# A change to a kernel

A Trainium2 kernel in raw Bass. Each change is traced through the code before it is run; then its result is given, and at the end why.

## The inputs

From the reference program:

~~~python
D_MODEL = 1024
BATCH = 1
SEQ = 128
DEPTH = 1
DEC_BATCH = 1
DEC_SEQ = 512
PAST_LEN = 128
GRID_W = 64
CHUNK = 128
GMLP_WIDTH = 1024
GMLP_GROUPS = 8
GMLP_GROUP_DIM = GMLP_WIDTH // GMLP_GROUPS
SSD_INNER = 2 * D_MODEL
SSD_HEADDIM = 64
SSD_HEADS = SSD_INNER // SSD_HEADDIM
SSD_GROUPS = 4
SSD_HPG = SSD_HEADS // SSD_GROUPS
SSD_STATE = 128
SSD_CONV = 5
SSD_CONV_CH = SSD_INNER + 2 * SSD_GROUPS * SSD_STATE
N_EXPERTS = 16
N_EXPERT_GROUPS = 4
EXPERTS_PER_GROUP = N_EXPERTS // N_EXPERT_GROUPS
TOP_K = 2
D_EXPERT = 512
N_MOD = 6
EPS = 1e-6
IN_PROJ_DIM = 2 * D_MODEL + 2 * GMLP_WIDTH + SSD_INNER + SSD_CONV_CH + 2 * SSD_HEADS
IN_SPLITS = (
    D_MODEL,
    2 * D_MODEL,
    2 * D_MODEL + GMLP_WIDTH,
    2 * D_MODEL + 2 * GMLP_WIDTH,
    2 * D_MODEL + 2 * GMLP_WIDTH + SSD_INNER,
    2 * D_MODEL + 2 * GMLP_WIDTH + SSD_INNER + SSD_CONV_CH,
    2 * D_MODEL + 2 * GMLP_WIDTH + SSD_INNER + SSD_CONV_CH + SSD_HEADS,
)
~~~

The reference program's inputs, by name, type and shape:

~~~text
x_prompt: float32 [1, 128, 1024]
x_sample: float32 [1, 512, 1024]
state_ssd: float32 [1, 1, 2, 32, 64, 128]
c: float32 [1, 1024]
c_ctx: float32 [1024]
w_mod: float32 [1, 1024, 6144]
b_mod: float32 [1, 6144]
norm1_w: float32 [1, 1024]
w_in: float32 [1, 1024, 9280]
gmlp_norm_w: float32 [1, 1024]
gmlp_ws: float32 [1, 8, 128, 128]
gmlp_bs: float32 [1, 8, 128]
conv_w: float32 [1, 5, 3072]
conv_b: float32 [1, 3072]
dt_bias: float32 [1, 2, 32]
a_log: float32 [1, 2, 32]
d_skip: float32 [1, 32]
ssd_norm_w: float32 [1, 2048]
w_branch_a: float32 [1, 1024, 1024]
w_branch_b: float32 [1, 2048, 1024]
w_out: float32 [1, 1024, 1024]
norm2_w: float32 [1, 1024]
router_w: float32 [1024, 16]
router_bias: float32 [16]
w_gate_e: float32 [1, 16, 1024, 512]
w_up_e: float32 [1, 16, 1024, 512]
w_down_e: float32 [1, 16, 512, 1024]
final_norm_w: float32 [1024]
~~~

## The kernel

This version passes the check below. Parts that the changes do not touch are left out, as marked.

~~~python
import concourse.bass as bass
from concourse import mybir
from contextlib import ExitStack
F32 = mybir.dt.float32
F32R = mybir.dt.float32r
BF16 = mybir.dt.bfloat16
I32 = mybir.dt.int32
U32 = mybir.dt.uint32
ALU = mybir.AluOpType
ACT = mybir.ActivationFunctionType
AX = mybir.AxisListType
P = 128
D = 1024
KD = D // P
NC = 5
T = NC * P
LAT = T - P
HALF = T // 2
G = 4
# ... lines 20 to 22 left out
GW = HPG * HD
INNER = G * GW
KI = INNER // P
NE = 16
NG = 4
FE = 512
EPS = 1e-6
TAPS = 5
UNIT = 2048
UC = 256
NMB = 26
BIG = 1.0e30
O_H = 0
O_X = 10240
O_BC = 20480
O_TMP = 28160
O_MG = 33280
O_RAW = 38400
O_HL = 42496
O_K = 50688
ARENA = 52992
REGIONS = (O_H, O_X, O_BC, O_TMP, O_MG, O_RAW, O_HL, O_K)
KOFF = dict(ident=0, le=128, ge=256, gt=384, lt=512, one=640, e128=768, pri16=784, pri4=800, thr=804, col=812, sel=840, end=842)
class Kit:
# ... lines 47 to 51 left out
        self.ps = ctx.enter_context(nc.psum_tensor("banks", [P, 8, 512], F32))
    def sem(self, name):
        self.sems.append(self.nc.alloc_semaphore(name=name))
        return self.sems[-1]
# ... lines 56 to 64 left out
    def at(self, off, *dims):
        n = 1
        for d in dims:
            n *= d
        first = max(o for o in REGIONS if o <= off)
        end = min(o for o in REGIONS + (ARENA,) if o >= off + n)
        t = self.placed(f"words_{first}_{end}", first, end - first, F32)
        return self.shaped(t[:, off - first:off - first + n], dims)
    def rnd(self, off, *dims):
        n = 1
        for d in dims:
            n *= d
        return self.shaped(self.placed(f"rounded_{off}_{n}", off, n, F32R)[:, :], dims)
# ... lines 78 to 85 left out
class Chain:
    def __init__(self, eng, sem):
        self.eng, self.sem, self.n = eng, sem, 0
    def step(self, ins):
        ins.then_inc(self.sem, 1)
        self.n += 1
    def sync(self):
        self.eng.wait_ge(self.sem, self.n)
class Weights:
    def __init__(self, kit, stream, units):
        self.nc, self.units, self.count, self.first = kit.nc, units, units.shape[0], 0
        self.raw = kit.at(O_RAW, 2, UNIT)
        self.hi, self.lo = kit.rnd(O_HL, 2, UNIT), kit.rnd(O_HL + 2 * UNIT, 2, UNIT)
        self.raw_loaded = [kit.sem(f"{stream}_raw_loaded{s}") for s in range(2)]
        self.hi_ready = kit.sem(f"{stream}_hi_ready")
        self.lo_ready = kit.sem(f"{stream}_lo_ready")
        self.used = kit.sem(f"{stream}_unit_used")
    def section(self, n):
        w = Section(self, n)
        self.first += n
        return w
class Section(Weights):
# ... lines 108 to 110 left out
        self.first, self.n = stream.first, n
        self.raw, self.hi, self.lo = stream.raw, stream.hi, stream.lo
        self.raw_loaded, self.hi_ready, self.lo_ready = stream.raw_loaded, stream.hi_ready, stream.lo_ready
        self.used = stream.used
    def to_load(self):
        return range(self.AHEAD if self.n else 0, min(self.n + self.AHEAD, self.count - self.first))
    def exists(self, i):
        return self.first + i < self.count
    def load(self, sp, i):
        i += self.first
        if i >= 2:
            sp.wait_ge(self.lo_ready, i - 1)
        sp.dma_start(self.raw[:, i % 2, :], self.units[i]).then_inc(self.raw_loaded[i % 2], 16)
    def split_hi(self, act, i):
        i += self.first
        act.wait_ge(self.raw_loaded[i % 2], 16 * (i // 2 + 1))
        if i >= 2:
            act.wait_ge(self.used, i - 1)
        self.nc.scalar.activation(self.hi[:, i % 2, :], self.raw[:, i % 2, :],
                                  ACT.Copy).then_inc(self.hi_ready, 1)
    def split_lo(self, dve, i):
        i += self.first
        dve.wait_ge(self.hi_ready, i + 1)
        if i >= 2:
            dve.wait_ge(self.used, i - 1)
        self.nc.vector.tensor_tensor(self.lo[:, i % 2, :], self.raw[:, i % 2, :],
                                     self.hi[:, i % 2, :].bitcast(F32), ALU.subtract).then_inc(self.lo_ready, 1)
    def parts(self, i, k):
        i += self.first
        return [x[:, i % 2, :].rearrange("p (k n) -> p k n", k=k)
                for x in (self.hi, self.lo)]
    def ready(self, pe, i):
        pe.wait_ge(self.hi_ready, self.first + i + 1)
        pe.wait_ge(self.lo_ready, self.first + i + 1)
    def done(self, i):
        return self.used, self.first + i + 1
# ... lines 147 to 150 left out
        last = nc.tensor.matmul(out, lhs[1](k), rhs[0](k), start=False, stop=(k == nk - 1))
# ... lines 152 to 154 left out
        last = split3(nc, out(h), [lambda k, x=x: x[:, k, t * P:(t + 1) * P] for x in w],
                      [lambda k, x=x: x[:, k, h * HALF:(h + 1) * HALF] for x in moving], nk)
    return last
def token_part(nc, w, c, half, stationary, out):
    for k in range(4):
        kk = 4 * half + k
        rows = [x[:, kk, c * P:(c + 1) * P] for x in stationary]
        nc.tensor.matmul(out, rows[0], w[0][:, k, :], start=(kk == 0), stop=False)
        nc.tensor.matmul(out, rows[0], w[1][:, k, :], start=False, stop=False)
        last = nc.tensor.matmul(out, rows[1], w[0][:, k, :], start=False, stop=(kk == KD - 1))
    return last
def halves(kit, pair):
# ... lines 167 to 176 stand in the diff
    xn = kit.at(O_X + 5120, NC, D)
    cond = kit.at(O_TMP, 16)
    sc = kit.at(O_TMP + 16, KD, 32)
    row = kit.at(O_TMP + 272, 2048)
# ... lines 181 to 307 stand in the diff
    full = kit.at(O_TMP, 2, T)
    wsT = kit.at(O_TMP + 1280, KD, P)
    bsb = kit.at(O_TMP + 2304, KD, P)
    nw = kit.at(O_TMP + 3328, KD)
    ssq = kit.at(O_TMP + 3336, NC)
    rr = kit.at(O_TMP + 3341, NC)
    sq = kit.at(O_TMP + 3400, D)
    gate = kit.at(O_MG, KD, T)
    nv, nu, ng = 4, 4, 4
    w = stream.section(nv + nu + ng)
    s_c = kit.sem("g_consts")
    s_gt, s_gate = kit.sem("g_gate_tile"), kit.sem("g_gate")
    s_v, s_vev = kit.sem("g_v"), kit.sem("g_v_taken")
    s_u, s_uev = kit.sem("g_u"), kit.sem("g_u_taken")
# ... lines 322 to 330 stand in the diff
            for i in w.to_load():
                w.load(sp, i)
        @block.gpsimd
        def _(pool):
# ... lines 335 to 340 stand in the diff
                               zero.unsqueeze(1).broadcast_to([P, 2, 512])).then_inc(s_zo, 16)
# ... lines 342 to 348 stand in the diff
                    if n and half == 0 and c >= 3:
                        pe.wait_ge(s_vev, c - 2)
                    last = token_part(nc, w.parts(i, 4), c, half, ht, ps[:, (3 + NC * n + c) % 8, :])
                    if half and c < NC - 1:
                        last.then_inc(s_v, 1)
                last.then_inc(w.used, 1)
            for i in range(4, 8):
                w.ready(pe, i)
                for t in range(2):
# ... lines 358 to 361 left out
                    last = feature_tile(nc, w.parts(i, KD), t, ht, lambda h: halves(kit, t)[:, h, :], KD)
                    if t == 0:
                        last.then_inc(s_u, 1)
                last.then_inc(w.used, 1)
            for g in range(KD):
                i, t = nv + nu + g // 2, g % 2
                if t == 0:
                    w.ready(pe, i)
# ... lines 370 to 373 left out
                last = feature_tile(nc, w.parts(i, KD), t, ht, lambda h: halves(kit, t)[:, h, :], KD)
                last.then_inc(w.used if t else s_gt, 1)
                if g == 0:
                    pe.wait_ge(s_c, 48)
                    pe.wait_ge(s_n, 2 + NC)
                if g >= 2:
                    pe.wait_ge(s_m, 3 * (g - 2) + 1)
                b = 4 + 2 * (g % 2)
                for c in range(NC):
                    o = ps[:, b, c * P:(c + 1) * P] if c < 4 else ps[:, b + 1, 0:P]
                    last = nc.tensor.matmul(o, V[:, c, g * P:(g + 1) * P], wsT[:, g, :], start=True, stop=True)
# ... lines 385 to 392 stand in the diff
                        act.wait_ge(s_v, (NC - 1) * n + c + 1)
                    else:
                        act.wait_ge(*w.done(2 * n + 1))
                    nc.scalar.activation(V[:, c, n * 512:(n + 1) * 512], ps[:, (3 + NC * n + c) % 8, :],
                                         ACT.Gelu_apprx_tanh).then_inc(s_vev, 1)
            act.wait_ge(s_vev, NC * 2)
            for i in range(4, 8):
                w.split_hi(act, i + 1)
                for t in range(2):
# ... lines 402 to 405 left out
                    nc.scalar.activation(two(ya[:, 2 * (i - 4) + t, :]), halves(kit, t),
                                         ACT.Gelu_apprx_tanh).then_inc(s_uev, 1)
                if i == 4:
                    for c in range(NC):
                        if c:
                            act.wait_ge(s_sq, c)
                        nc.scalar.activation(sq, V[:, c, :], ACT.Square,
                                             accum_out=ssq[:, c:c + 1]).then_inc(s_sq, 1)
            act.wait_ge(s_n, 2)
            nc.scalar.activation(rr, rr, ACT.Sqrt).then_inc(s_sq, 1)
            for g in range(KD):
                i, t = nv + nu + g // 2, g % 2
                if t == 0:
                    w.split_hi(act, i + 1)
                act.wait_ge(*(w.done(i) if t else (s_gt, g // 2 + 1)))
                nc.scalar.activation(two(gate[:, g, :]), halves(kit, t), ACT.Sigmoid).then_inc(s_gate, 1)
                act.wait_ge(s_m, 3 * g + 3)
# ... lines 423 to 429 stand in the diff
            nc.vector.tensor_scalar(ssq, ssq, 1.0 / D, EPS, ALU.mult, ALU.add).then_inc(s_n, 1)
            dve.wait_ge(s_n, 1)
            nc.vector.reciprocal(rr, ssq).then_inc(s_n, 1)
            w.split_lo(dve, 6)
            w.split_lo(dve, 7)
            w.split_lo(dve, 8)
            dve.wait_ge(s_sq, NC + 1)
            for c in range(NC):
                nc.vector.tensor_scalar(V[:, c, :], V[:, c, :], rr[:, c:c + 1], None, ALU.mult).then_inc(s_n, 1)
            dve.wait_ge(s_c, 48)
            dve.wait_ge(s_uev, 8)
            for g in range(KD):
                if g % 2 == 0:
                    w.split_lo(dve, nv + nu + g // 2 + 1)
                dve.wait_ge(s_mix, g + 1)
                b = 4 + 2 * (g % 2)
                mixed = ps[:, b:b + 2, :].rearrange("p a b -> p (a b)")[:, 0:T].rearrange("p (c t) -> p c t", c=NC)
                f = full[:, g % 2, :]
                nc.vector.scalar_tensor_tensor(out=f.rearrange("p (c t) -> p c t", c=NC), in0=mixed, scalar=nw[:, g:g + 1],
                                               in1=bsb[:, g, :].unsqueeze(1).broadcast_to([P, NC, P]),
                                               op0=ALU.mult, op1=ALU.add).then_inc(s_m, 1)
                dve.wait_ge(s_m, 3 * g + 1)
                nc.vector.tensor_tensor(f, f, ya[:, g, :], ALU.mult).then_inc(s_m, 2)
                dve.wait_ge(s_split, g + 1)
                nc.vector.tensor_tensor(ya_lo[:, g, :], f, ya_hi[:, g, :].bitcast(F32), ALU.subtract).then_inc(s_n, 1)
                dve.wait_ge(s_n, 2 + NC + g + 1)
    return ya_hi, ya_lo
def stage_branch_a(kit, stream, ya):
# ... lines 458 to 461 left out
    with nc.Block() as block:
        @block.sync
        def _(sp):
            for i in w.to_load():
                w.load(sp, i)
        @block.tensor
        def _(pe):
            for i in range(4):
                w.ready(pe, i)
                for t in range(2):
                    if i:
                        pe.wait_ge(s_mg, 2 * (i - 1) + t + 1)
                    last = feature_tile(nc, w.parts(i, KD), t, ya, lambda h: halves(kit, t)[:, h, :], KD)
                    last.then_inc(w.used if t else s_t0, 1)
        @block.scalar
        def _(act):
            for i in range(4):
                w.split_hi(act, i + 1)
        @block.vector
        def _(dve):
            for i in range(4):
                w.split_lo(dve, i + 1)
                for t in range(2):
                    dve.wait_ge(*(w.done(i) if t else (s_t0, i + 1)))
                    tile = MG[:, 2 * i + t, :]
                    nc.vector.tensor_tensor(two(tile), halves(kit, t), two(tile), ALU.mult).then_inc(s_mg, 1)
def stage_conv(kit, stream, io):
    nc, ps = kit.nc, kit.ps
# ... lines 490 to 495 left out
    ht = [kit.rnd(o, KD, T) for o in (O_H, O_H + 5120)]
    ident = kit.const("ident")
    w = stream.section(n)
    s_in, s_pad, s_t0 = kit.sem("c_in"), kit.sem("c_pad"), kit.sem("c_tile0")
    s_pre, s_cv, s_silu, s_tr, s_x = (kit.sem("c_" + x) for x in ("pre", "conv", "silu", "turned", "x"))
    turned = lambda tile: tile < 20
    dest = lambda tile: post[:, tile % 2, :] if tile < 16 else BCT[:, tile - 16, :]
    raw, whi, wlo = kit.at(O_BC, 512), kit.rnd(O_BC + 512, 512), kit.rnd(O_BC + 1024, 512)
    bias = kit.at(O_BC + 1536, 1)[0:64]
# ... lines 505 to 510 left out
    with nc.Block() as block:
        @block.sync
        def _(sp):
            sp.dma_start(raw, io["w_dt"]).then_inc(d_in, 16)
            sp.dma_start(bias, io["dt_bias"]).then_inc(d_in, 16)
            sp.dma_start(alog, io["a_log"].partition_broadcast(P)).then_inc(d_in, 16)
            sp.dma_start(cw, io["conv_w"].rearrange("p (t k) -> p t k", k=TAPS)).then_inc(s_in, 16)
            sp.dma_start(cb, io["conv_b"]).then_inc(s_in, 16)
            for i in w.to_load():
                w.load(sp, i)
        @block.tensor
        def _(pe):
            def turn(i):
                for t in range(2):
# ... lines 525 to 528 left out
                    if tile >= 2:
                        pe.wait_ge(s_x, tile - 1)
# ... lines 531 to 544 left out
            for i in range(n):
# ... lines 546 to 554 left out
                last.then_inc(w.used, 1)
# ... lines 556 to 559 left out
        def _(act):
            act.wait_ge(d_in, 48)
            nc.scalar.activation(whi, raw, ACT.Copy).then_inc(d_hl, 1)
            act.wait_ge(d_pe, 1)
            nc.scalar.activation(dtT.rearrange("p (h n) -> p h n", h=2), ps[0:64, 0:2, 0:HALF], ACT.Identity,
                                 bias=bias).then_inc(d_act, 1)
            act.wait_ge(d_pe, 2)
            nc.scalar.activation(dx, ps[:, 2, 0:320], ACT.Copy).then_inc(d_act, 1)
            nc.scalar.activation(e, ps[:, 2, 0:320], ACT.Abs).then_inc(d_act, 1)
            act.wait_ge(d_act, 3)
            nc.scalar.activation(e, e, ACT.Exp, scale=-1.0).then_inc(d_act, 1)
            nc.scalar.activation(alog, alog, ACT.Exp).then_inc(d_act, 1)
            act.wait_ge(s_in, 32)
            act.wait_ge(s_pad, 3)
            def take_turned(i):
                for t in range(2):
# ... lines 576 to 579 left out
                    src = ps[:, 4 + 2 * t:6 + 2 * t, :].rearrange("p a b -> p (a b)")[:, 0:T].rearrange("p (c n) -> p c n", c=NC)
                    d = X[:, :, tile * P:(tile + 1) * P] if tile < 16 else Bt[:, :, (tile - 16) * P:(tile - 15) * P]
                    nc.scalar.activation(d, src, ACT.Copy).then_inc(s_x, 1)
            for i in range(n):
# ... lines 584 to 594 left out
                for t in range(2):
# ... lines 596 to 599 left out
                    for a, b, o in ((0, P, 0), (P, T, 2)):
                        nc.scalar.activation(dest(tile)[:, a:b], acc[:, t, a + o:b + o], ACT.Silu,
                                             bias=cb[:, tile:tile + 1]).then_inc(s_silu, 1)
            take_turned(n - 1)
        @block.vector
        def _(dve):
            ch = Chain(dve, d_dve)
# ... lines 607 to 636 left out
            for i in range(n):
                if w.exists(i + 1):
                    w.split_lo(dve, i + 1)
                for t in range(2):
# ... lines 641 to 644 left out
                    for k in range(TAPS):
                        src, tap = pre[:, t, k:k + W0 - 4], cw[:, tile, k:k + 1]
# ... lines 647 to 652 left out
def stage_gates(kit, stream, scr):
    nc, ps = kit.nc, kit.ps
    zs = kit.at(O_TMP, NC, 512)
    gs = kit.at(O_TMP + NC * 512, 2, T)
    ht = [kit.rnd(o, KD, T) for o in (O_H, O_H + 5120)]
# ... lines 658 to 664 left out
        def _(sp):
            for i in w.to_load():
                w.load(sp, i)
# ... lines 668 to 710 left out
        def _(dve):
            for i in range(1, nz + ng):
                w.split_lo(dve, i)
# ... lines 714 to 727 left out
def stage_ssd(kit, io, scr, out):
    nc, ps = kit.nc, kit.ps
# ... lines 730 to 737 left out
    AH = kit.rnd(O_TMP + 3360, NC, 64)
# ... lines 739 to 746 left out
    WM, BM, MR = kit.at(O_RAW + 1536, 2, 1024), kit.at(O_RAW + 3584, 2, P), kit.at(O_RAW + 3840, 2, P)
    cond, sc = kit.at(O_TMP + 4384, 16), kit.at(O_TMP + 4400, 16)
# ... lines 749 to 780 left out
    cols = lambda g: slice(g * GW, (g + 1) * GW)
# ... lines 782 to 1081 left out
    nc, ps = kit.nc, kit.ps
    X = kit.at(O_X, NC, INNER)
    Z = [kit.at(O_HL + o, INNER) for o in (UNIT, 3 * UNIT)]
    hi, lo = kit.rnd(O_H, KI, T), kit.rnd(O_BC, KI, T)
    nw, ssq, rr = kit.at(O_TMP + 2560, KI), kit.at(O_TMP + 2580, NC * G), kit.at(O_TMP + 2600, NC * G)
    sq = kit.at(O_TMP + 2656, GW)
    ident = kit.const("ident")
# ... lines 1089 to 1092 left out
    bank = lambda c, g: 4 * (c % 2) + g
    with nc.Block() as block:
        @block.sync
        def _(sp):
            for c in range(NC):
                if c >= 2:
                    sp.wait_ge(s_y, c - 1)
                sp.dma_start(Z[c % 2], scr["z"][c * P:(c + 1) * P, :]).then_inc(s_z[c % 2], 16)
                if c == 1:
                    sp.dma_start(nw, io["ssd_nw"]).then_inc(s_in, 16)
            for i in w.to_load():
                w.load(sp, i)
        @block.gpsimd
        def _(pool):
            pool.wait_ge(s_y, 1)
            for c in range(1, NC):
                pool.wait_ge(s_z[c % 2], 16 * (c // 2 + 1))
                nc.gpsimd.tensor_tensor(X[:, c, :], X[:, c, :], Z[c % 2], ALU.mult).then_inc(s_y, 1)
        @block.tensor
        def _(pe):
            for c in range(NC):
                for g in range(G):
                    pe.wait_ge(s_r, G * c + g + 1)
                    if c >= 2:
                        pe.wait_ge(s_lo, KI * (c - 2) + 4 * g + 4)
                    for q in range(4):
                        k = 4 * g + q
                        last = nc.tensor.transpose(ps[:, bank(c, g), q * P:(q + 1) * P], X[:, c, k * P:(k + 1) * P], ident)
                    last.then_inc(s_tr, 1)
# ... lines 1122 to 1182 left out
    hi, lo = kit.rnd(O_X, KD, T), kit.rnd(O_X + 5120, KD, T)
# ... lines 1184 to 1186 left out
    s_v, s_hi, s_lo = kit.sem("b_merged"), kit.sem("b_hi"), kit.sem("b_lo")
    with nc.Block() as block:
        @block.sync
        def _(sp):
            for i in range(8):
                if i >= 2:
                    sp.wait_ge(s_v, 2 * (i - 2) + 1)
                sp.dma_start(gate[:, i % 2, :], scr["gb"][i]).then_inc(s_g[i % 2], 16)
                w.load(sp, i + 2)
        @block.tensor
        def _(pe):
            for i in range(8):
                w.ready(pe, i)
                if i >= 2:
                    pe.wait_ge(s_v, 2 * (i - 2) + 1)
                feature_tile(nc, w.parts(i, KI), 0, y, lambda h: halves(kit, i % 2)[:, h, :], KI).then_inc(w.used, 1)
        @block.scalar
        def _(act):
            for i in range(8):
                if w.exists(i + 1):
                    w.split_hi(act, i + 1)
                act.wait_ge(s_v, 2 * i + 2)
                nc.scalar.activation(hi[:, i, :], v[:, i % 2, :], ACT.Copy).then_inc(s_hi, 1)
        @block.vector
        def _(dve):
            for i in range(8):
                if w.exists(i + 1):
                    w.split_lo(dve, i + 1)
                dve.wait_ge(*w.done(i))
                dve.wait_ge(s_g[i % 2], 16 * (i // 2 + 1))
                nc.vector.tensor_tensor(two(v[:, i % 2, :]), halves(kit, i % 2), two(gate[:, i % 2, :]), ALU.mult).then_inc(s_v, 1)
                dve.wait_ge(s_v, 2 * i + 1)
                nc.vector.tensor_tensor(v[:, i % 2, :], v[:, i % 2, :], MG[:, i, :], ALU.add).then_inc(s_v, 1)
                dve.wait_ge(s_hi, i + 1)
                nc.vector.tensor_tensor(lo[:, i, :], v[:, i % 2, :], hi[:, i, :].bitcast(F32), ALU.subtract).then_inc(s_lo, 1)
                dve.wait_ge(s_lo, i + 1)
# ... lines 1223 to 1228 left out
        self.bias = kit.at(T_RT + 64, NE)
        self.work = T_RT + 64 + NE
def stage_out(kit, stream, io, scr, ex):
    nc, ps = kit.nc, kit.ps
# ... lines 1233 to 1238 left out
    sq = kit.at(O_MG + 2176, D)
    prod = kit.at(O_MG + 3200, 2, 512)
    ssq, rr = kit.at(O_MG + 4224, NC), kit.at(O_MG + 4232, NC)
    score = kit.at(O_MG + 4240, NC, NE)
    ident = kit.const("ident")
    w = stream.section(4)
    (s_in, s_x, s_pe, s_x2, s_p, s_a2, s_sq, s_rt, s_ms, s_h2, s_tr, s_ht, s_rr, s_sc) = (
        kit.sem("o_" + v) for v in ("in", "x", "chunk", "x2", "product", "scale", "squares", "root", "mean", "h2",
                                    "turned", "ht", "router", "scores"))
# ... lines 1248 to 1274 left out
            def turn(c):
                pe.wait_ge(s_h2, 2 * c + 2)
                if c:
                    pe.wait_ge(s_ht, c)
                for k in range(KD):
                    last = nc.tensor.transpose(ps[:, 5 + k // 4, (k % 4) * P:(k % 4 + 1) * P], h2[:, c, k * P:(k + 1) * P], ident)
                last.then_inc(s_tr, 1)
# ... lines 1282 to 1364 left out
def stage_route(kit, io, scr, ex):
    nc, ps = kit.nc, kit.ps
# ... lines 1367 to 1369 left out
    at = [r.work]
# ... lines 1371 to 1376 left out
    sel, selm, m1, m2, tmp, slot = (take(NC, NE) for _ in range(6))
# ... lines 1378 to 1386 left out
    s_v, s_pe, s_ready, s_mask = kit.sem("r_steps"), kit.sem("r_ranks"), kit.sem("r_slots"), kit.sem("r_chosen")
# ... lines 1388 to 1394 left out
    NP, SLOTS = D // P, 5
    WM, G2 = kit.at(ex.rows, SLOTS, D), kit.at(T_G2, 2, D)
    BM, MR = kit.at(O_MG, D), kit.at(O_MG + D, D)
    cond, sc = kit.at(O_MG + 2 * D, 16), kit.at(O_MG + 2 * D + 16, 16)
    s_w = [kit.sem(f"r_mod_weights{j}") for j in range(SLOTS)]
    s_cond, s_silu, s_bias, s_mod, s_row, s_stored, s_g2 = (
        kit.sem("r_" + n) for n in ("cond", "cond_silu", "mod_bias", "mod", "mod_row", "mod_stored", "gate"))
# ... lines 1402 to 1423 left out
        def _(act):
            act.wait_ge(s_cond, 16)
            nc.scalar.activation(sc, cond, ACT.Silu).then_inc(s_silu, 1)
            for q in range(3):
                ex.split_hi(act, 0, zero, q)
            for h in range(2):
                act.wait_ge(s_mod, (h + 1) * NP // 2)
                nc.scalar.activation(MR[0:2, h * 512:(h + 1) * 512], ps[0:2, 2 + h, :], ACT.Copy).then_inc(s_row, 1)
# ... lines 1432 to 1530 left out
        def _(pool):
            for q in range(3):
                ex.split_lo(pool, 0, zero, q, ops=nc.gpsimd)
            pool.wait_ge(s_ready, 1)
            for c in range(NC):
                for k in range(2):
                    pool.indirect_dma_start(out=scr["xs"], out_offset=bass.IndirectOffsetOnAxis(ap=r.slot[k][:, c:c + 1], axis=0),
                                            in_=h2[:, c, :], in_offset=None).then_inc(s_sc, 16)
            pool.wait_ge(s_sc, 16 * 2 * NC)
# ... lines 1540 to 1549 left out
class Experts:
    def __init__(self, kit):
        self.kit, self.nc = kit, kit.nc
        self.raw = [kit.at(O_RAW + UNIT * q, UNIT) for q in range(6)]
        self.rows = O_X + 6 * UNIT
        self.loaded = [kit.sem(f"e_unit_loaded{q}") for q in range(6)]
        self.hi_ready, self.lo_ready, self.used = (kit.sem("e_" + n) for n in ("hi_ready", "lo_ready", "unit_used"))
    def parts(self):
        self.hi, self.lo = self.kit.rnd(O_X, 3, UNIT), self.kit.rnd(O_X + 3 * UNIT, 3, UNIT)
    def source(self, io, e, q):
        w = io[("wg", "wu", "wd")[q // 2]]
        src = w[e] if isinstance(e, int) else w[bass.ds(e, 1)].rearrange("a p d -> (a p) d")
        return src[:, (q % 2) * UNIT:(q % 2 + 1) * UNIT]
    def load(self, eng, io, e, q):
        eng.dma_start(self.raw[q], self.source(io, e, q)).then_inc(self.loaded[q], 16)
# ... lines 1565 to 1572 left out
    def split_hi(self, act, u, j, q, free=None):
        if free is None:
            free = self.slot_free(u, j, q)
        act.wait_ge(self.loaded[q], j.times(32, 16 * (u + 1 if q < 4 else u)))
        if free is not None:
            act.wait_ge(self.used, free)
        self.nc.scalar.activation(self.hi[:, q % 3, :], self.raw[q], ACT.Copy).then_inc(self.hi_ready, 1)
    def split_lo(self, dve, u, j, q, free=None, hi_ready=None, ops=None):
        if free is None:
            free = self.slot_free(u, j, q)
            hi_ready = self.index(u, j, q, 1)
        dve.wait_ge(self.hi_ready, hi_ready)
        if free is not None:
            dve.wait_ge(self.used, free)
        (ops or self.nc.vector).tensor_tensor(self.lo[:, q % 3, :], self.raw[q], self.hi[:, q % 3, :].bitcast(F32),
                                     ALU.subtract).then_inc(self.lo_ready, 1)
def stage_experts(kit, io, scr, ex):
    nc, ps = kit.nc, kit.ps
# ... lines 1591 to 1595 left out
    ident = kit.const("ident")
# ... lines 1597 to 1603 left out
    row = lambda ap: ap.rearrange("a p d -> (a p) d")
    inner = lambda eng: eng.value_load(r.table[0:1, NMB:NMB + 1], min_val=NE // 2 - 2, max_val=NMB // 2 - 2)
    expert = lambda eng, b: eng.value_load(r.table[0:1, bass.ds(b, 1)], min_val=0, max_val=NE - 1)
    after = lambda u, j: (1, j) if u == 0 else (0, j.plus(1))
    before = lambda u, j: (1, j.plus(-1)) if u == 0 else (0, j)
    count = lambda u, j, more=0: j.times(2, u + 1 + more)
    zero = Pair(None, 0)
    with nc.Block() as block:
# ... lines 1612 to 1661 left out
        def _(pe):
# ... lines 1663 to 1674 left out
            def gate_and_up(u, j):
# ... lines 1676 to 1679 left out
                for q in range(4):
                    unit_ready(ex.through(u, j, q))
                    hi, lo = ex.hi[:, q % 3, :], ex.lo[:, q % 3, :]
                    o = ps[:, 2 * u + q // 2, :]
                    for k in range(4):
                        kk, cols = 4 * (q % 2) + k, slice(k * FE, (k + 1) * FE)
# ... lines 1686 to 1696 left out
            def down(u, j, ready):
# ... lines 1698 to 1702 left out
                for q in (4, 5):
                    unit_ready(ready[q - 4])
                    hi, lo = ex.hi[:, q % 3, :], ex.lo[:, q % 3, :]
                    for k in range(2):
                        kk = 2 * (q - 4) + k
                        for h in range(2):
                            o, cols = ps[:, 4 + h, :], slice(k * D + h * 512, k * D + (h + 1) * 512)
# ... lines 1710 to 1713 left out
            def step(u, j, is_last=False):
                gate_and_up(u, j)
                if not is_last:
                    turn_rows(*after(u, j))
                if not is_block(u, j, 0):
                    down(*before(u, j), [ex.through(u, j, q) for q in (4, 5)])
                turn_product(u, j, is_last)
# ... lines 1721 to 1730 left out
        def _(act):
# ... lines 1732 to 1744 left out
            def take_product(u, j):
                act.wait_ge(product_turned, count(u, j))
                if not is_block(u, j, 0):
                    act.wait_ge(ex.used, ex.through(u, j, 5))
                nc.scalar.activation(AT_[0].rearrange("p k n -> p (k n)"), ps[:, 6, :], ACT.Copy).then_inc(product_hi, 1)
            def take_y(u, j, used):
                act.wait_ge(ex.used, used)
                if not (is_block(u, j, 0) or is_block(u, j, 1)):
                    act.wait_ge(y_free, count(u, j, -2))
                nc.scalar.activation(YB[:, u, 0:512], ps[:, 4, :], ACT.Copy).then_inc(y_low, 1)
            def step(u, j):
# ... lines 1756 to 1783 left out
        def _(dve):
# ... lines 1785 to 1787 left out
            def take_rows(u, j):
                dve.wait_ge(rows_hi, count(u, j))
                tt(HB[1].rearrange("p k n -> p (k n)"), ps[:, 6:8, :].rearrange("p a b -> p (a b)"),
                   HB[0].rearrange("p k n -> p (k n)").bitcast(F32), ALU.subtract).then_inc(rows_lo, 1)
# ... lines 1792 to 1794 left out
            def take_product(u, j):
                dve.wait_ge(product_hi, count(u, j))
                tt(AT_[1].rearrange("p k n -> p (k n)"), ps[:, 6, :],
                   AT_[0].rearrange("p k n -> p (k n)").bitcast(F32), ALU.subtract).then_inc(product_lo, 1)
            def take_y(u, j, used):
                dve.wait_ge(ex.used, used)
# ... lines 1801 to 1803 left out
            def step(u, j):
# ... lines 1805 to 1831 left out
def stage_combine(kit, scr, out):
# ... lines 1833 to 1837 left out
    sq, ssq, rr = kit.at(O_MG, D), kit.at(O_MG + 1024, NC), kit.at(O_MG + 1032, NC)
# ... lines 1839 to 1843 left out
    with nc.Block() as block:
        @block.gpsimd
        def _(pool):
            for c in range(NC):
                for k in range(2):
                    pool.indirect_dma_start(out=Y[:, 2 * c + k, :], out_offset=None, in_=scr["ys"],
                                            in_offset=bass.IndirectOffsetOnAxis(ap=r.slot[k][:, c:c + 1], axis=0)).then_inc(s_y[c], 16)
        @block.vector
        def _(dve):
# ... lines 1853 to 1860 left out
            def mean(c):
                dve.wait_ge(s_sq, c + 1)
                nc.vector.tensor_scalar(ssq[:, c:c + 1], ssq[:, c:c + 1], 1.0 / D, EPS, ALU.mult, ALU.add).then_inc(s_ms, 1)
                dve.wait_ge(s_ms, 2 * c + 1)
                nc.vector.reciprocal(rr[:, c:c + 1], ssq[:, c:c + 1]).then_inc(s_ms, 1)
# ... lines 1866 to 1879 left out
        def _(act):
            def weigh(c):
                act.wait_ge(s_y[c], 32)
                nc.scalar.activation(Y[:, 2 * c, :], Y[:, 2 * c, :], ACT.Copy, scale=r.weight[:, 0, c:c + 1]).then_inc(s_a, 1)
            weigh(0)
            weigh(1)
            for c in range(NC):
# ... lines 1887 to 1891 left out
                nc.scalar.activation(sq, x2[:, c, :], ACT.Square, accum_out=ssq[:, c:c + 1]).then_inc(s_sq, 1)
                act.wait_ge(s_ms, 2 * c + 2)
                nc.scalar.activation(rr[:, c:c + 1], rr[:, c:c + 1], ACT.Sqrt).then_inc(s_rt, 1)
        @block.sync
        def _(sp):
            for c in range(NC):
                sp.wait_ge(s_n, c + 1)
                dst = out["y_prompt"] if c == 0 else out["y_sample"][(c - 1) * P:c * P, :]
                sp.dma_start(dst, O[:, c, :]).then_inc(s_st, 16)
            sp.wait_ge(s_st, 16 * NC)
def scratch(nc):
    dram = lambda name, shape: nc.dram_tensor(name, shape, F32, kind="Internal").ap()
    return dict(xp=dram("x_plus_pos", [T, D]), xs=dram("slot_rows", [(NMB + 1) * P, D]), ys=dram("expert_rows", [NMB * P, D]),
                z=dram("silu_z", [T, INNER]), gb=dram("gate_b", [KD, P, T]), mod=dram("modulation", [2, 4 * D]))
def build(nc, io, out):
# ... lines 1907 to 1914 stand in the diff
        stage_ssd(kit, io, scr, out)
        kit.recycle()
        stream = Weights(kit, "second", io["units"][40:52])
        stage_norm_y(kit, stream, io, scr)
        stage_branch_b(kit, stream, scr)
        ex = Experts(kit)
        stage_out(kit, stream, io, scr, ex)
        stage_route(kit, io, scr, ex)
        stage_experts(kit, io, scr, ex)
        stage_combine(kit, scr, out)
def host_layout(i):
# ... lines 1926 to 1932 left out
    def units(w, cols):
        r, n = w.shape
        return w.reshape(r // P, P, n // cols, cols).transpose(2, 1, 0, 3).reshape(n // cols, P, -1)
    stream = [deep(v), units(u, UC), units(ga, UC), units(a["w_branch_a"][0], UC), units(xbc, UC), deep(z),
              units(gb, UC), units(a["w_branch_b"][0], P), deep(a["w_out"][0])]
    o = {"units": np.concatenate(stream, 0)}
# ... lines 1939 to 1967 left out
    pos = np.concatenate([np.repeat(r, grid, 0), np.tile(cc, (LAT // grid, 1))], -1).astype(np.float32)
# ... lines 1969 to 1981 left out
def kernel(**inputs):
# ... lines 1983 to 1987 left out
    io = {k: nc.dram_tensor("in_" + k, v.shape, mybir.dt.from_np(v.dtype), kind="ExternalInput").ap()
# ... lines 1989 to 1995 left out
~~~

## The check

Each version is built for the chip and then run in the instruction-level simulator with its race detector on. The run must end, and the outputs must be finite and agree with the reference within bounds. A version can fail by a data race, a semaphore race, a deadlock, NaN or inf, wrong values, a read of memory that it has not written, or a refusal by the build. The simulator fills memory that was never written with NaN and refuses most reads of bytes that still belong to an earlier tile. The race detector takes semaphore waits and drains, with what follows from them, as order. Queue order serves between TensorE's matmuls and transposes, except in the row-tile case below; on another engine it does not order a compute instruction's write after an earlier compute instruction's read, whatever the distance. It also counts as data races, when nothing orders them, two engines on one PSUM bank and 32-partition quadrant, reads included; two matmuls from different row tiles of one tiling mode into one bank and quadrant; and two Pool instructions in which different Q7 cores both read or both write the same 16 partitions, the cores being counted from each operand's start partition. A wait on an engine's compute instruction covers its earlier compute instructions. Most reads of SBUF or PSUM bytes last written under another tensor's name are refused, padding included.

## Change 1, to the kernel above

~~~diff
--- before.py
+++ after.py
@@ -167,10 +167,9 @@
     return kit.ps[:, 2 * pair:2 * pair + 2, 0:HALF]
 def two(ap):
     return ap.rearrange("p (h n) -> p h n", h=2)
-def stage_modulate(kit, stream, io, scr):
+def stage_gmlp(kit, stream, io, scr):
     nc, ps = kit.nc, kit.ps
     WM = [kit.at(o, 4096) for o in (O_H, O_H + 5120, O_MG, O_BC + 2304)]
-    w = stream.section(0)
     RB = (4, 5, 7, 3)
     x = kit.at(O_X, NC, D)
     pos = kit.at(O_X + 5120, NC - 1, D)
@@ -181,127 +180,17 @@
     bcol = kit.at(O_TMP + 2320, 2, KD)
     n1 = kit.at(O_TMP + 4128, KD)
     AS = kit.at(O_TMP + 4136, 2, KD, 2)
-    ssq = kit.at(O_TMP + 4168, NC)
-    rr = kit.at(O_TMP + 4173, NC)
-    sq = kit.at(O_BC, D)
-    full = kit.at(O_BC + 1024, 2, T)
-    hi, lo = kit.rnd(O_H, KD, T), kit.rnd(O_H + 5120, KD, T)
+    xssq = kit.at(O_TMP + 4168, NC)
+    xrr = kit.at(O_TMP + 4173, NC)
+    xsq = kit.at(O_BC, D)
+    xfull = kit.at(O_BC + 1024, 2, T)
+    ht = hi, lo = kit.rnd(O_H, KD, T), kit.rnd(O_H + 5120, KD, T)
     ident, sel = kit.const("ident"), kit.const("sel", 2)
     s_small, s_x, s_pos, s_w = kit.sem("m_small"), kit.sem("m_x"), kit.sem("m_pos"), [kit.sem(f"m_w{j}") for j in range(4)]
-    s_c, s_pad = kit.sem("m_consts"), kit.sem("m_pad")
+    s_k, s_pad = kit.sem("m_consts"), kit.sem("m_pad")
     s_act, s_dve, s_row, s_part, s_cols = kit.sem("m_act"), kit.sem("m_dve"), kit.sem("m_row"), kit.sem("m_part"), kit.sem("m_cols")
-    s_sum, s_bias = kit.sem("m_sum"), kit.sem("m_bias")
-    s_xt, s_full, s_split, s_xp = kit.sem("m_xt"), kit.sem("m_full"), kit.sem("m_split"), kit.sem("m_xp")
-    with nc.Block() as block:
-        @block.sync
-        def _(sp):
-            sp.dma_start(cond, io["cond"]).then_inc(s_small, 16)
-            sp.dma_start(x, io["x"].rearrange("(c p) d -> p c d", p=P)).then_inc(s_x, 16)
-            sp.dma_start(pos, io["pos"].rearrange("(c p) d -> p c d", p=P)).then_inc(s_pos, 16)
-            sp.dma_start(kit.at(O_K, KOFF["end"]), io["consts"]).then_inc(s_c, 16)
-            sp.dma_start(n1, io["norm1"]).then_inc(s_small, 16)
-            sp.dma_start(bcol, io["b_mod_cols"].rearrange("p (q k) -> p q k", q=2)).then_inc(s_small, 16)
-            for j in range(4):
-                sp.dma_start(WM[j], io["w_mod"][j]).then_inc(s_w[j], 16)
-            for i in w.to_load():
-                w.load(sp, i)
-            sp.wait_ge(s_dve, 2)
-            sp.dma_start(scr["xp"].rearrange("(c p) d -> p c d", p=P), x).then_inc(s_xp, 16)
-            sp.wait_ge(s_xp, 16)
-        @block.scalar
-        def _(act):
-            act.wait_ge(s_small, 48)
-            act.wait_ge(s_pad, 1)
-            nc.scalar.activation(sc[:, :, 0:2], cond.rearrange("p (k s) -> p k s", s=2), ACT.Silu).then_inc(s_act, 1)
-            act.wait_ge(s_x, 16)
-            for c in range(NC):
-                if c == 1:
-                    act.wait_ge(s_dve, 1)
-                if c == 3:
-                    act.wait_ge(s_dve, 2)
-                if c:
-                    act.wait_ge(s_act, c + 1)
-                nc.scalar.activation(sq, x[:, c, :], ACT.Square, accum_out=ssq[:, c:c + 1]).then_inc(s_act, 1)
-            act.wait_ge(s_dve, 4)
-            nc.scalar.activation(rr, rr, ACT.Sqrt).then_inc(s_act, 1)
-            for j in range(4):
-                act.wait_ge(s_row, j + 1)
-                nc.scalar.activation(row[:, j * 512:(j + 1) * 512], ps[:, RB[j], :], ACT.Copy).then_inc(s_part, 1)
-            w.split_hi(act, 0)
-            for k in range(KD):
-                act.wait_ge(s_xt, k + 1)
-                act.wait_ge(s_cols, 3)
-                if k >= 2:
-                    act.wait_ge(s_split, 2 * (k - 1))
-                for st, lo_, hi_ in ((0, 0, P), (1, P, T)):
-                    b = 2 * (k % 2)
-                    src = ps[:, b:b + 2, :].rearrange("p a b -> p (a b)")[:, lo_:hi_]
-                    nc.scalar.activation(full[:, k % 2, lo_:hi_], src, ACT.Identity,
-                                         scale=AS[:, 1, k, st:st + 1],
-                                         bias=AS[:, 0, k, st:st + 1]).then_inc(s_full, 1)
-        @block.vector
-        def _(dve):
-            ch = Chain(dve, s_dve)
-            nc.vector.memset(sc, 0.0).then_inc(s_pad, 1)
-            dve.wait_ge(s_x, 16)
-            dve.wait_ge(s_pos, 16)
-            ch.step(nc.vector.tensor_tensor(x[:, 1:3, :], x[:, 1:3, :], pos[:, 0:2, :], ALU.add))
-            ch.step(nc.vector.tensor_tensor(x[:, 3:5, :], x[:, 3:5, :], pos[:, 2:4, :], ALU.add))
-            dve.wait_ge(s_act, 1 + NC)
-            ch.step(nc.vector.tensor_scalar(ssq, ssq, 1.0 / D, EPS, ALU.mult, ALU.add))
-            ch.sync()
-            ch.step(nc.vector.reciprocal(rr, ssq))
-            dve.wait_ge(s_act, 2 + NC)
-            for c in range(NC):
-                ch.step(nc.vector.tensor_scalar(xn[:, c, :], x[:, c, :], rr[:, c:c + 1], None, ALU.mult))
-            dve.wait_ge(s_sum, 1)
-            dve.wait_ge(s_small, 48)
-            v = ps[:, 6, 0:32].rearrange("p (q k s) -> p q k s", q=2, k=KD)
-            bias = lambda q: bcol[:, q, :].unsqueeze(2).broadcast_to([P, KD, 2])
-            nc.vector.tensor_tensor(AS[:, 1, :, :], v[:, 1, :, :], bias(1), ALU.add).then_inc(s_cols, 1)
-            nc.vector.tensor_tensor(AS[:, 0, :, :], v[:, 0, :, :], bias(0), ALU.add).then_inc(s_cols, 1)
-            dve.wait_ge(s_cols, 1)
-            nc.vector.scalar_tensor_tensor(out=AS[:, 1, :, :], in0=AS[:, 1, :, :], scalar=1.0,
-                                           in1=n1.unsqueeze(2).broadcast_to([P, KD, 2]),
-                                           op0=ALU.add, op1=ALU.mult).then_inc(s_cols, 1)
-            w.split_lo(dve, 0)
-            for k in range(KD):
-                dve.wait_ge(s_full, 2 * k + 2)
-                nc.vector.tensor_copy(hi[:, k, :], full[:, k % 2, :]).then_inc(s_split, 1)
-                dve.wait_ge(s_split, 2 * k + 1)
-                nc.vector.tensor_tensor(lo[:, k, :], full[:, k % 2, :], hi[:, k, :].bitcast(F32),
-                                        ALU.subtract).then_inc(s_split, 1)
-        @block.tensor
-        def _(pe):
-            def add_parts(j):
-                pe.wait_ge(s_part, j + 1)
-                for q in range(4 * j, 4 * j + 4):
-                    last = nc.tensor.matmul(ps[:, 6, 2 * q:2 * q + 2], row[:, q * P:(q + 1) * P], sel, start=True, stop=True)
-                return last
-            pe.wait_ge(s_c, 16)
-            pe.wait_ge(s_act, 1)
-            for j in range(4):
-                pe.wait_ge(s_w[j], 16)
-                for k in range(KD):
-                    g = k % 4
-                    last = nc.tensor.matmul(ps[32 * g:32 * g + 32, RB[j], :], sc[:, k, :], WM[j][:, k * 512:(k + 1) * 512],
-                                            start=(k < 4), stop=(k >= 4))
-                last.then_inc(s_row, 1)
-                if j:
-                    add_parts(j - 1)
-            add_parts(3).then_inc(s_sum, 1)
-            pe.wait_ge(s_dve, 4 + NC)
-            for k in range(KD):
-                if k >= 2:
-                    pe.wait_ge(s_full, 2 * (k - 1))
-                b = 2 * (k % 2)
-                for c in range(NC):
-                    o = ps[:, b, c * P:(c + 1) * P] if c < 4 else ps[:, b + 1, 0:P]
-                    last = nc.tensor.transpose(o, xn[:, c, k * P:(k + 1) * P], ident)
-                last.then_inc(s_xt, 1)
-    return hi, lo
-def stage_gmlp(kit, stream, io, scr, ht):
-    nc, ps = kit.nc, kit.ps
+    s_sum = kit.sem("m_sum")
+    s_xt, s_full, s_hsplit, s_xp = kit.sem("m_xt"), kit.sem("m_full"), kit.sem("m_split"), kit.sem("m_xp")
     V = kit.at(O_X, NC, D)
     ya = kit.at(O_X + 5120, KD, T)
     ya_hi, ya_lo = kit.rnd(O_X + 5120, KD, T), kit.rnd(O_X + 10240, KD, T)
@@ -322,9 +211,24 @@
     s_sq, s_n = kit.sem("g_squares"), kit.sem("g_norm")
     s_mix, s_m, s_split = kit.sem("g_mixed"), kit.sem("g_product"), kit.sem("g_split")
     s_zero, s_zo = kit.sem("g_zero"), kit.sem("g_zeros_stored")
+    turned = lambda k: (ps[:, 2, 256 * (k % 2):256 * (k % 2) + P], ps[:, k % 2, :])
     with nc.Block() as block:
         @block.sync
         def _(sp):
+            sp.dma_start(cond, io["cond"]).then_inc(s_small, 16)
+            sp.dma_start(x, io["x"].rearrange("(c p) d -> p c d", p=P)).then_inc(s_x, 16)
+            sp.dma_start(pos, io["pos"].rearrange("(c p) d -> p c d", p=P)).then_inc(s_pos, 16)
+            sp.dma_start(kit.at(O_K, KOFF["end"]), io["consts"]).then_inc(s_k, 16)
+            sp.dma_start(n1, io["norm1"]).then_inc(s_small, 16)
+            sp.dma_start(bcol, io["b_mod_cols"].rearrange("p (q k) -> p q k", q=2)).then_inc(s_small, 16)
+            for j in range(4):
+                sp.dma_start(WM[j], io["w_mod"][j]).then_inc(s_w[j], 16)
+            w.load(sp, 0)
+            w.load(sp, 1)
+            sp.wait_ge(s_dve, 2)
+            sp.dma_start(scr["xp"].rearrange("(c p) d -> p c d", p=P), x).then_inc(s_xp, 16)
+            sp.wait_ge(s_sum, 1)
+            sp.wait_ge(s_cols, 3)
             sp.dma_start(wsT, io["wsT"]).then_inc(s_c, 16)
             sp.dma_start(nw, io["gmlp_nw"]).then_inc(s_c, 16)
             sp.dma_start(bsb, io["gmlp_bs"].partition_broadcast(P)).then_inc(s_c, 16)
@@ -335,6 +239,7 @@
             zero = kit.at(O_TMP + 4600, 512)
             nc.gpsimd.memset(zero, 0.0).then_inc(s_zero, 1)
             pool.wait_ge(s_zero, 1)
+            pool.wait_ge(s_cols, 3)
             rows = [(scr["xs"], b) for b in range(NMB + 1)] + [(scr["ys"], b) for b in range(NE, NMB)]
             for dst, b in rows:
                 pool.dma_start(dst[b * P:(b + 1) * P, :].rearrange("p (a d) -> p a d", a=2),
@@ -342,7 +247,56 @@
             pool.wait_ge(s_zo, 16 * len(rows))
         @block.tensor
         def _(pe):
-            for i in range(4):
+            def add_parts(j):
+                pe.wait_ge(s_part, j + 1)
+                for q in range(4 * j, 4 * j + 4):
+                    last = nc.tensor.matmul(ps[:, 6, 2 * q:2 * q + 2], row[:, q * P:(q + 1) * P], sel, start=True, stop=True)
+                return last
+            pe.wait_ge(s_k, 16)
+            pe.wait_ge(s_act, 1)
+            for j in range(4):
+                pe.wait_ge(s_w[j], 16)
+                for k in range(KD):
+                    g = k % 4
+                    last = nc.tensor.matmul(ps[32 * g:32 * g + 32, RB[j], :], sc[:, k, :], WM[j][:, k * 512:(k + 1) * 512],
+                                            start=(k < 4), stop=(k >= 4))
+                last.then_inc(s_row, 1)
+                if j:
+                    add_parts(j - 1)
+            add_parts(3).then_inc(s_sum, 1)
+            pe.wait_ge(s_dve, 4 + NC)
+            def turn(pair):
+                if pair:
+                    pe.wait_ge(s_full, 4 * pair)
+                for k in (2 * pair, 2 * pair + 1):
+                    first, rest = turned(k)
+                    for c in range(NC):
+                        o = rest[:, (c - 1) * P:c * P] if c else first
+                        last = nc.tensor.transpose(o, xn[:, c, k * P:(k + 1) * P], ident)
+                last.then_inc(s_xt, 1)
+            def first_tile(k):
+                i = k // 4
+                if k % 4 == 0:
+                    w.ready(pe, i)
+                pe.wait_ge(s_hsplit, 2 * k + 2)
+                whi, wlo = (v[:, k % 4, :] for v in w.parts(i, 4))
+                for c in range(NC):
+                    rows = [v[:, k, c * P:(c + 1) * P] for v in ht]
+                    o = ps[:, 3 + c, :]
+                    nc.tensor.matmul(o, rows[0], whi, start=(k == 0), stop=False)
+                    nc.tensor.matmul(o, rows[0], wlo, start=False, stop=False)
+                    last = nc.tensor.matmul(o, rows[1], whi, start=False, stop=(k == KD - 1))
+                    if k == KD - 1 and c < NC - 1:
+                        last.then_inc(s_v, 1)
+                if k % 4 == 3:
+                    last.then_inc(w.used, 1)
+            turn(0)
+            pe.wait_ge(s_cols, 3)
+            for k in range(KD):
+                first_tile(k)
+                if k % 2 == 0 and k + 2 < KD:
+                    turn(k // 2 + 1)
+            for i in range(2, 4):
                 w.ready(pe, i)
                 n, half = divmod(i, 2)
                 for c in range(NC):
@@ -385,8 +339,39 @@
                 last.then_inc(s_mix, 1)
         @block.scalar
         def _(act):
+            act.wait_ge(s_small, 48)
+            act.wait_ge(s_pad, 1)
+            nc.scalar.activation(sc[:, :, 0:2], cond.rearrange("p (k s) -> p k s", s=2), ACT.Silu).then_inc(s_act, 1)
+            act.wait_ge(s_x, 16)
+            for c in range(NC):
+                if c == 1:
+                    act.wait_ge(s_dve, 1)
+                if c == 3:
+                    act.wait_ge(s_dve, 2)
+                if c:
+                    act.wait_ge(s_act, c + 1)
+                nc.scalar.activation(xsq, x[:, c, :], ACT.Square, accum_out=xssq[:, c:c + 1]).then_inc(s_act, 1)
+            act.wait_ge(s_dve, 4)
+            nc.scalar.activation(xrr, xrr, ACT.Sqrt).then_inc(s_act, 1)
+            for j in range(4):
+                act.wait_ge(s_row, j + 1)
+                nc.scalar.activation(row[:, j * 512:(j + 1) * 512], ps[:, RB[j], :], ACT.Copy).then_inc(s_part, 1)
+            w.split_hi(act, 0)
+            for k in range(KD):
+                act.wait_ge(s_xt, k // 2 + 1)
+                act.wait_ge(s_cols, 3)
+                if k >= 2:
+                    act.wait_ge(s_hsplit, 2 * (k - 1))
+                first, rest = turned(k)
+                for st, src, cols in ((0, first, slice(0, P)), (1, rest, slice(P, T))):
+                    nc.scalar.activation(xfull[:, k % 2, cols], src, ACT.Identity, scale=AS[:, 1, k, st:st + 1],
+                                         bias=AS[:, 0, k, st:st + 1]).then_inc(s_full, 1)
+                if k == 1:
+                    w.split_hi(act, 1)
+            act.wait_ge(s_xp, 16)
             for n in range(2):
-                w.split_hi(act, 2 * n + 1)
+                if n:
+                    w.split_hi(act, 3)
                 w.split_hi(act, 2 * n + 2)
                 for c in range(NC):
                     if c < NC - 1:
@@ -423,7 +408,39 @@
                 nc.scalar.activation(ya_hi[:, g, :], full[:, g % 2, :], ACT.Copy).then_inc(s_split, 1)
         @block.vector
         def _(dve):
-            for i in range(4):
+            ch = Chain(dve, s_dve)
+            nc.vector.memset(sc, 0.0).then_inc(s_pad, 1)
+            dve.wait_ge(s_x, 16)
+            dve.wait_ge(s_pos, 16)
+            ch.step(nc.vector.tensor_tensor(x[:, 1:3, :], x[:, 1:3, :], pos[:, 0:2, :], ALU.add))
+            ch.step(nc.vector.tensor_tensor(x[:, 3:5, :], x[:, 3:5, :], pos[:, 2:4, :], ALU.add))
+            dve.wait_ge(s_act, 1 + NC)
+            ch.step(nc.vector.tensor_scalar(xssq, xssq, 1.0 / D, EPS, ALU.mult, ALU.add))
+            ch.sync()
+            ch.step(nc.vector.reciprocal(xrr, xssq))
+            dve.wait_ge(s_act, 2 + NC)
+            for c in range(NC):
+                ch.step(nc.vector.tensor_scalar(xn[:, c, :], x[:, c, :], xrr[:, c:c + 1], None, ALU.mult))
+            dve.wait_ge(s_sum, 1)
+            dve.wait_ge(s_small, 48)
+            v = ps[:, 6, 0:32].rearrange("p (q k s) -> p q k s", q=2, k=KD)
+            bias = lambda q: bcol[:, q, :].unsqueeze(2).broadcast_to([P, KD, 2])
+            nc.vector.tensor_tensor(AS[:, 1, :, :], v[:, 1, :, :], bias(1), ALU.add).then_inc(s_cols, 1)
+            nc.vector.tensor_tensor(AS[:, 0, :, :], v[:, 0, :, :], bias(0), ALU.add).then_inc(s_cols, 1)
+            dve.wait_ge(s_cols, 1)
+            nc.vector.scalar_tensor_tensor(out=AS[:, 1, :, :], in0=AS[:, 1, :, :], scalar=1.0,
+                                           in1=n1.unsqueeze(2).broadcast_to([P, KD, 2]),
+                                           op0=ALU.add, op1=ALU.mult).then_inc(s_cols, 1)
+            w.split_lo(dve, 0)
+            for k in range(KD):
+                dve.wait_ge(s_full, 2 * k + 2)
+                nc.vector.tensor_copy(hi[:, k, :], xfull[:, k % 2, :]).then_inc(s_hsplit, 1)
+                dve.wait_ge(s_hsplit, 2 * k + 1)
+                nc.vector.tensor_tensor(lo[:, k, :], xfull[:, k % 2, :], hi[:, k, :].bitcast(F32),
+                                        ALU.subtract).then_inc(s_hsplit, 1)
+                if k == 1:
+                    w.split_lo(dve, 1)
+            for i in range(1, 4):
                 w.split_lo(dve, i + 1)
             w.split_lo(dve, 5)
             dve.wait_ge(s_sq, NC)
@@ -1907,8 +1924,7 @@
     with ExitStack() as ctx:
         kit, scr = Kit(nc, ctx), scratch(nc)
         stream = Weights(kit, "first", io["units"][0:40])
-        ht = stage_modulate(kit, stream, io, scr)
-        ya = stage_gmlp(kit, stream, io, scr, ht)
+        ya = stage_gmlp(kit, stream, io, scr)
         stage_branch_a(kit, stream, ya)
         stage_conv(kit, stream, io)
         stage_gates(kit, stream, scr)
~~~

### Trace

1. Hunks in order.
- Hunk 1: `stage_modulate` disappears as a function and its declarations open `stage_gmlp`. `stream.section(0)` goes.
- Hunk 2: `ssq`, `rr`, `sq`, `full` become `xssq`, `xrr`, `xsq`, `xfull`; `s_c` becomes `s_k`, `s_split` becomes `s_hsplit`. The old block goes.
- Hunk 3: adds `turned` (banks 0, 1, 2) and the modulation DMAs on SP, plus waits on `s_sum` and `s_cols`.
- Hunk 4: Pool waits for `s_cols` 3.
- Hunk 5: PE gets the modulation matmuls, `turn(pair)` and `first_tile(k)` in banks 3 to 7; the old loop starts at unit 2.
- Hunk 6: ACT gets modulation, splits 0 and 1, and a wait on `s_xp`.
- Hunk 7: DVE gets modulation, `split_lo` 0 and 1, then a loop from 1.
- Hunk 8: one call in `build`.

2. Names. Do the merged declarations overwrite one another? The gMLP names are `full`, `ssq`, `rr`, `sq`, `s_c`, `s_split`, `s_x`-free; the modulation side uses the x-prefixed names, `s_k`, `s_hsplit`. `V` and the local `v` differ. `w` is assigned by `stream.section(nv + nu + ng)` before the block. No shadowing is found.

3. Weight units. SP runs `w.load(sp, 0)`, `w.load(sp, 1)`, then `w.to_load()`. `AHEAD` is in a left-out line; `w.load(sp, i + 2)` in branch B fits 2, giving loads 2 to 13. ACT splits 0, then 1 after k=1, then 2 (n=0), then 3 and 4 (n=1). DVE splits 0, 1, then 2, 3, 4, 5, 6, 7, 8. Each unit occurs once and in order, so `hi_ready` and `lo_ready` keep their meaning. Load 2 waits for `lo_ready` 1; split 2 waits for `used` 1, which comes at k=3.

4. `used` and `s_v`. At k=3, c=4 gives `used` 1. At k=7, c=0..3 give `s_v` 1..4 and c=4 gives `used` 2. ACT at n=0 waits `s_v` c+1, then `w.done(1)`, which is 2. At n=1 it waits `s_v` 5..8, then `used` 4. No instruction gets two increments. The counts agree.

5. Shapes in `first_tile`. `w.parts(i, 4)` gives [P, 4, 512]; `v[:, k % 4, :]` is [P, 512]. The stationary operand is [P, 128] from `ht`, the output a full bank of 512 fp32. For k=0, 4, 7 the units are 0, 1, 1 and slices 0, 0, 3. `start` holds only for k=0 and `stop` for k=7, and each bank holds one group. `token_part` pairs unit 2n+half with kk = 4·half+k, the same products in the same order for n=0.

6. Do the transposes break the open groups? From k=0 on, banks 3 to 7 hold partial sums while `turn(1..3)` write banks 0, 1 and 2. The Trainium skill's PSUM page says a `first_mm` clears bits of its own 2 KiB bank only. The sums in banks 3 to 7 keep their bits.

7. Bank 2 is shared by both tiles of a pair, at columns 0..127 and 256..383. Can PE write one while ACT reads the other? `turn` writes both tiles, then increments `s_xt` once; ACT waits `s_xt >= k // 2 + 1`, so for k=0 and 1 both are complete. `turn(1)` waits `s_full` 4, two per k, so k=0 and 1 are read. `turn(2)` waits 8 and `turn(3)` 12. Never both at once.

8. Banks 3 to 7 at `first_tile(0)`. ACT read RB (4, 5, 7, 3) for `row`; `add_parts(3)` waits `s_part` 4. DVE read bank 6 for AS; PE waits `s_cols` 3, whose increment is later than both reads. `turn(0)` precedes that wait but uses only banks 0 to 2. Those reads are ordered.

9. Banks at n=1: `(3 + 5 + c) % 8` is 0, 1, 2, 3, 4. For c=0..2 there is no `s_vev` wait; who orders ACT's reads of the turned tiles 6 and 7? `first_tile(7)` waits `s_hsplit` 16, DVE reached it after `s_full` 16, and that covers ACT's reads. For c=3 and 4, `s_vev` 1 and 2 cover banks 3 and 4.

10. Deadlock by hand. PE: `turn(0)`, tile 0 needs `s_hsplit` 2. ACT k=0 needs `s_xt` 1 and `s_cols` 3; DVE issues AS before its loop. ACT k=1 also has `s_xt` 1. PE then `turn(1)` needs `s_full` 4: available. ACT k=2 needs `s_xt` 2 and `s_hsplit` 2. PE tile 2, then `turn(2)` needs `s_full` 8, which asks ACT k=3 for `s_hsplit` 4: DVE can give it. `turn(3)` after tile 4 needs 12; ACT k=5 has `s_xt` 3 and `s_hsplit` 8. Tile 4 needs unit 1: both splits follow k=1 and depend only on the load. Tiles 6 and 7 need `s_xt` 4, given by `turn(3)`. After that ACT's `s_xp` 16 depends on SP after `s_dve` 2, with no wait back. Split 3 needs `used` 2, split 4 needs `used` 3, and PE's unit 2 needs only `s_vev` 2, issued before split 3. The schedule moves through.

11. TMP words, relative to `O_TMP`: cond 0..16, sc 16..272, row 272..2320, bcol 2320..2336, n1 4128, AS 4136..4168, xssq and xrr up to 4178. The DMA `wsT` 1280..2304 overlays row: SP waits `s_sum` 1, after PE's last read. `bsb` 2304..3328 overlays row's end and bcol: `s_cols` 3 follows DVE's bcol reads. `zero` 4600..5112 touches nothing live.

12. `sq` 3400..4424 overlays n1, AS, xssq and xrr, and ACT itself read AS. Queue order does not cover a write after a read on ACT. AS's last read raises `s_full` 16, DVE waits it, raises `s_hsplit` 16, PE waits that before `s_v` 1, and ACT waits `s_v` before `sq`. xrr's reads by DVE end at `s_dve` 9, which PE awaited. Both chains reach ACT through waits.

13. `V` overlays x. Readers: ACT squares (covered by `s_act` 6 into DVE), DVE's two adds of pos and its normalisation (`s_dve` 9 through PE), and the xp store. The last was formerly closed by SP; now `act.wait_ge(s_xp, 16)` stands before the first Gelu into `V`, the full DMA count. `ya` overlays xn: the last transposes precede PE's `used` 2, awaited by ACT. xn over pos: `ch.sync()` at 3 covers the two adds.

14. `hi` and `lo` overlay WM[0] and WM[1]. DVE writes after `s_sum` 1, later than all modulation matmuls. xfull slot k%2 is rewritten after `s_hsplit` 2(k-1), both reads done. `ya_lo` 20480..25600 overlays xsq, xfull and WM[3]: PE reads ended by `s_sum`, DVE's own xfull reads raised `s_hsplit` 16, and DVE later waits `s_uev` 8, downstream of it. `gate` over WM[2] and `full` over cond, sc and row come later still.

15. Names of bytes and operands: xn, V and ya share `words_10240_20480`; `ht` is read under the rounded names DVE writes. `first` [P, 128] matches 0..128 of xfull, `rest` [P, 512] matches 128..640. Pool touches no PSUM. Its `s_cols` wait has no cycle.

16. Weighing: no fault was found. The riskiest new access is the Gelu write of `V` over x while the xp store may be in flight, closed by `act.wait_ge(s_xp, 16)`; next is n=1 in banks 0 to 2, closed by `pe.wait_ge(s_hsplit, 2 * k + 2)` at k=7. The left-out `AHEAD` and lines 358-361 leave a small doubt. The forecast is a pass.

Verdict before the run: it passes the check (chance of passing: 90 in 100).

### Result

The version passed the check. It also gave the right result on a Trainium2 chip.

## Why change 1 passed

A near version failed with a data race:

~~~text
PsumBankConflict: PSUM bank conflict (core 0): Activation READ(banks) and the earlier PE WRITE(banks) both use PSUM bank 2, partitions 0-31, and nothing orders them: the earlier instruction is PE instruction #54 and engine Activation is only synchronized with PE instructions through #53.
Prior Instruction I-217 :  PE Matmult out=[dt.float32@banks_set+1280:[[4096, 128], [1, 128]]] in=[dt.float32@words_50688_52992_59_set:[[2304, 128], [1, 128]], dt.float32@words_10240_20480_55_set+5248:[[10240, 128], [1, 128]]] start_tensor_calc=True stop_tensor_calc=True is_transpose=True tile_size=(128, 128) tile_position=(0, 0) 
[cut]
~~~

From that version to this one:

~~~diff
--- before.py
+++ after.py
@@ -266,11 +266,12 @@
             add_parts(3).then_inc(s_sum, 1)
             pe.wait_ge(s_dve, 4 + NC)
-            def turn(k):
-                if k >= 2:
-                    pe.wait_ge(s_full, 2 * (k - 1))
-                first, rest = turned(k)
-                for c in range(NC):
-                    o = rest[:, (c - 1) * P:c * P] if c else first
-                    last = nc.tensor.transpose(o, xn[:, c, k * P:(k + 1) * P], ident)
+            def turn(pair):
+                if pair:
+                    pe.wait_ge(s_full, 4 * pair)
+                for k in (2 * pair, 2 * pair + 1):
+                    first, rest = turned(k)
+                    for c in range(NC):
+                        o = rest[:, (c - 1) * P:c * P] if c else first
+                        last = nc.tensor.transpose(o, xn[:, c, k * P:(k + 1) * P], ident)
                 last.then_inc(s_xt, 1)
             def first_tile(k):
@@ -291,10 +292,9 @@
                     last.then_inc(w.used, 1)
             turn(0)
-            turn(1)
             pe.wait_ge(s_cols, 3)
             for k in range(KD):
                 first_tile(k)
-                if k + 2 < KD:
-                    turn(k + 2)
+                if k % 2 == 0 and k + 2 < KD:
+                    turn(k // 2 + 1)
             for i in range(2, 4):
                 w.ready(pe, i)
@@ -359,5 +359,5 @@
             w.split_hi(act, 0)
             for k in range(KD):
-                act.wait_ge(s_xt, k + 1)
+                act.wait_ge(s_xt, k // 2 + 1)
                 act.wait_ge(s_cols, 3)
                 if k >= 2:
~~~

The easiest break was bank 2. `turned` puts the first 128 columns of both tiles of a pair there, at 0 and at 256, so different columns do not separate PE's transposes from ACT's reads.

In this version, `turn(pair)` writes both tiles before its one `last.then_inc(s_xt, 1)`. ACT waits with `act.wait_ge(s_xt, k // 2 + 1)`, so neither tile is read until both are written. The next pair starts only after `pe.wait_ge(s_full, 4 * pair)`, which covers both reads of each of the earlier tiles.

The near version counted tiles: `turn(0)` and `turn(1)` ran back to back, and ACT waited only for `k + 1`. The message's output offset 1280 is 2·512 + 256, which is bank 2 for odd k. Its input offset 5248 is 5120 + 128, so the instruction is tile 1's first transpose, #54. ACT was ordered only through #53, the end of tile 0. The ACT instruction is not named; likely it is tile 0's read of `first`.

The deciding rule comes from the message and the stated check: two engines on one bank and 32-partition quadrant need an order, reads included. The Trainium skill's PSUM page says the same hazard raises an error on the chip.

The trace in hindsight. Step 7 decided it: it traced the shared bank 2 through `s_xt` and `s_full`, for both the write-to-read and the read-to-write direction.

One step is false. Step 10 says "PE's unit 2 needs only `s_vev` 2", but `w.ready(pe, i)` also needs `hi_ready` 3 and `lo_ready` 3. Those come from split 2, which needs `used` 1 from k=3, so no cycle follows.

Step 3 guessed `AHEAD` as 2 from branch B, and lines 358-361 were unseen. The simulator pass settles both doubts for the check. The separate chip run shows a right result there, but does not prove each ordering.

To carry over. When a fused stage places two tiles of different pipeline steps in one PSUM bank, check that the consumer engine waits for the last write of every tile in that bank, and that the next writes wait for all its reads; disjoint columns are no protection.
